# A change to a kernel

A Trainium2 kernel in Tile for eight cores. Each change is traced through the code before it is run; then its result is given, and at the end why.

## The inputs

From the reference program:

~~~python
D_MODEL = 1024
BATCH = 1
SEQ = 256
DEPTH = 2
HEAD_DIM = 64
ROPE_THETA = 10000.0
RMS_EPS = 1e-6
A_HEADS = 8
A_KV = 1
A_WINDOW = 128
A_QBLOCK = 128
B_HEADS = 8
B_KV = 2
CMP_LEN = 32
CMP_STRIDE = 16
CMP_HIDDEN = 256
SLC_LEN = 64
SLC_TOPN = 8
WIN_LEN = 512
B_QBLOCK = 128
FORCE_BONUS = 1e4
C_HEADS = 16
MOBA_BLOCK = 256
MOBA_TOPK = 3
C_QBLOCK = 32
A_QW = A_HEADS * HEAD_DIM
A_KVW = A_KV * HEAD_DIM
B_QW = B_HEADS * HEAD_DIM
B_KVW = B_KV * HEAD_DIM
B_GATEW = 3 * B_HEADS
C_W = C_HEADS * HEAD_DIM
EVEN_SIZES = (A_QW, A_KVW, A_KVW, A_QW, B_QW, B_KVW, B_KVW, B_KVW, B_KVW, B_KVW, B_KVW, B_GATEW, B_QW)
EVEN_WIDTH = A_QW + 2 * A_KVW + A_QW + B_QW + 6 * B_KVW + B_GATEW + B_QW
EVEN_OUT = A_QW + B_QW
ODD_SIZES = (C_W, C_W, C_W, C_W)
ODD_WIDTH = 4 * C_W
N_EVEN = (DEPTH + 1) // 2
N_ODD = DEPTH // 2
kernel_name = "hybrid_swa_nsa_moba_adaln_trunk"
_drawn_inputs = setup_float32
def setup_float32(seed: int = 0) -> dict:
    key = jax.random.key(0)
    ks = jax.random.split(key, 20)
    nrm = lambda k, shape, sc: jax.random.normal(k, shape, jnp.float32) * sc
    d = D_MODEL
    fl = CMP_LEN * HEAD_DIM
    return {
        "x": nrm(ks[0], (BATCH, SEQ, d), 1.0),
        "c": nrm(ks[1], (BATCH, d), 1.0),
        "w_ada": nrm(ks[2], (DEPTH, d, 3 * d), 0.5 * d ** -0.5),
        "b_ada": nrm(ks[3], (DEPTH, 3 * d), 0.01),
        "norm_g": 1.0 + nrm(ks[4], (DEPTH, d), 0.02),
        "w_in_even": nrm(ks[5], (N_EVEN, d, EVEN_WIDTH), d ** -0.5),
        "a_sinks": nrm(ks[6], (N_EVEN, A_HEADS), 0.5),
        "cmp_pe_k": nrm(ks[7], (N_EVEN, CMP_LEN, HEAD_DIM), 0.1),
        "cmp_w1_k": nrm(ks[8], (N_EVEN, fl, CMP_HIDDEN), fl ** -0.5),
        "cmp_w2_k": nrm(ks[9], (N_EVEN, CMP_HIDDEN, HEAD_DIM), CMP_HIDDEN ** -0.5),
        "cmp_pe_v": nrm(ks[10], (N_EVEN, CMP_LEN, HEAD_DIM), 0.1),
        "cmp_w1_v": nrm(ks[11], (N_EVEN, fl, CMP_HIDDEN), fl ** -0.5),
        "cmp_w2_v": nrm(ks[12], (N_EVEN, CMP_HIDDEN, HEAD_DIM), CMP_HIDDEN ** -0.5),
        "w_out_even": nrm(ks[13], (N_EVEN, EVEN_OUT, d), EVEN_OUT ** -0.5),
        "w_in_odd": nrm(ks[14], (N_ODD, d, ODD_WIDTH), d ** -0.5),
        "w_out_odd": nrm(ks[15], (N_ODD, C_W, d), C_W ** -0.5),
        "final_g": 1.0 + nrm(ks[16], (d,), 0.02),
    }
def setup_float32(seed=0):
    import zlib
    import numpy as np
    out = dict(_drawn_inputs(seed))
    spreads = {}
    factors = {'b_ada': 8.0,
     'norm_g': 8.0,
     'a_sinks': 8.0,
     'cmp_pe_k': 8.0,
     'cmp_w1_k': 4.694,
     'cmp_w2_k': 4.795,
     'cmp_pe_v': 8.0,
     'final_g': 2.865}
    for name, (base, spread) in spreads.items():
        noise = np.random.default_rng([zlib.crc32(name.encode()), seed]).standard_normal(out[name].shape)
        drawn = base * np.exp(spread * noise) if base else spread * noise
        out[name] = __import__('jax').numpy.asarray(drawn.astype(out[name].dtype))
    for name, factor in factors.items():
        out[name] = (out[name] * factor).astype(out[name].dtype)
    return out
def setup_inputs():
    return {k: jnp.asarray(v).astype(jnp.bfloat16) for k, v in setup_float32(0).items()}
~~~

## The kernel

This version passes the check below. Parts that the changes do not touch are left out, as marked.

~~~python
import numpy as np
import ml_dtypes
from concourse import mybir
import concourse.bass as bass
DT = mybir.dt
F32, F16, BF = DT.float32, DT.float16, DT.bfloat16
ALU = mybir.AluOpType
ACTF = mybir.ActivationFunctionType
AX = mybir.AxisListType
GROUPS = [list(range(8))]
NEG = -1e30
EPS = 1e-6
RB, RC, RSC = -3.3344550716194297, 4.9975207018395285, 7.091915587226941
NULL = -1e20
def _run(chains):
    heap = [(t, n, g) for n, (t, g) in enumerate(chains)]
    while heap:
        heap.sort(key=lambda e: (e[0], e[1]))
        t, n, g = heap.pop(0)
        try:
            heap.append((t + next(g), n, g))
        except StopIteration:
            pass
def input_shard_spec():
    cores = ("core_a", "core_b", "hbm")
# ... lines 26 to 55 left out
def kernel(tc, ins, outs):
# ... lines 57 to 65 left out
    with tc.sbuf_pool(name="sb", bufs=1) as sb, \
         tc.sbuf_pool(name="wk", bufs=2) as wk, \
         tc.psum_pool(name="pp", bufs=4) as pp, \
         tc.psum_pool(name="pt", bufs=2) as pt, \
         tc.psum_pool(name="pq", bufs=1) as pq, \
         tc.psum_pool(name="pw", bufs=1) as pw:
        def S(shape, dt, name):
            return sb.tile(shape, dt, name=name)
        def bank(pool, dt, name):
            n = 512 if dt == F32 else 1024
            tag = {id(pp): "pp", id(pt): "pt", id(pq): "pq"}[id(pool)]
            return pool.tile([128, n], dt, name=name, tag=tag)
        V, A, P, T = nc.vector, nc.scalar, nc.gpsimd, nc.tensor
        warm = pw.tile([128, 512], F32, name="warm")
# ... lines 80 to 86 left out
        def heat(n):
            for _ in range(n):
                T.matmul(warm[:], wsrc[:, 0:128], wsrc[:], start=True, stop=True)
        SYNC = mybir.DependencyInfo(mybir.DependencyClass.Sync, mybir.DependencyReason.SCHED_ONLY)
        gate = {}
        def gated(key, eng, fn):
            gate.setdefault(key, []).append((eng, fn))
        def release(key, after=None):
            trig = after
            for eng, fn in gate.pop(key, []):
                o, i_ = fn()
                d = eng.dma_start(out=o, in_=i_)
                tc.add_manual_dep(d.ins, (trig or cc.last_trigger).ins.name, SYNC, reason="loads behind the exchange")
# ... lines 100 to 104 left out
        def adasrc(l, h):
            return (wada[l][:, 4 * h:4 * h + 4, :],
                    ins["w_ada"][l, :, :].rearrange("(p k) c -> p k c", k=8)[:, 4 * h:4 * h + 4, :])
# ... lines 108 to 115 left out
        for i in range(2):
            sy.dma_start(out=x_sb[:, i, :], in_=ins["x"][0, 128 * i:128 * i + 128, :])
        A.activation(tanh0[:], wsrc[:, bass.ds(pida, 1)], ACTF.Tanh)
        w0 = S([128, 8, 387], BF, "w0")
        we = ins["w_in_even"]
# ... lines 121 to 124 left out
        def w0src(pos, n, off):
            return (w0[:, :, pos:pos + n], we[0, :, bass.ds(off, n)].rearrange("(k p) c -> p k c", p=128))
# ... lines 127 to 147 left out
        for h in range(2):
            gated("EK", sy, lambda h=h: adasrc(1, h))
        w1 = S([128, 8, 4, 128], BF, "w1")
        def w1src(j, a=0, b=8):
            return (w1[:, a:b, j, :],
                    ins["w_in_odd"][0, 128 * a:128 * b, bass.ds(pid * 128 + 1024 * j, 128)].rearrange("(k p) c -> p k c", p=128))
        for i, n in enumerate("kv"):
# ... lines 155 to 171 left out
        def rtab(t, i, u, a=0, b=64):
            return rope[:, t, i, a:b].unsqueeze(1).broadcast_to([128, u, b - a])
# ... lines 174 to 180 left out
        def rsqrt(y, parts, n):
            m = wk.tile([128, 1], F32, name="rq_m" + n)
            d = wk.tile([128, 8], F32, name="rq_d" + n)
            u = wk.tile([128, 1], F32, name="rq_u" + n)
            w = wk.tile([128, 1], F32, name="rq_w" + n)
            V.tensor_scalar(d[:], parts, RSC / 1024, RSC * EPS / 8, ALU.mult, ALU.add, accum_out=m[:])
            yield 200
            V.tensor_scalar(u[:].bitcast(DT.int32), m[:].bitcast(DT.int32), -0.5, 0x5F3759DF, ALU.mult, ALU.add)
            yield 200
            V.scalar_tensor_tensor(w[:], u[:], m[:], u[:], ALU.mult, ALU.mult)
            yield 200
            V.scalar_tensor_tensor(w[:], w[:], RB, w[:], ALU.add, ALU.mult)
            yield 200
            V.scalar_tensor_tensor(y, w[:], RC, u[:], ALU.add, ALU.mult)
            yield 200
            return m[:]
# ... lines 197 to 206 left out
        e2s = [S([128, 128], F16, f"e2s{i}") for i in range(2)]
        e2 = [S([128, 8, 128], F16, f"e2{i}") for i in range(2)]
        ess = [S([128, 1], F32, f"ess{i}") for i in range(2)]
        es = [S([128, 8, 1], F32, f"es{i}") for i in range(2)]
# ... lines 211 to 221 left out
        P.memset(g4[:], 1.0)
        va1 = S([128, 2, 2, 65], F16, "va1")
        P.memset(va1[:, :, :, 64:65], 1.0)
        E = mybir.EngineType
        bufs = [e0, f0, ec] + ek + e1 + e2 + es + e3 + e4 + et
        with tc.collective(replica_groups=GROUPS, sems=len(bufs), shared_outs=[b[:] for b in bufs]) as cc, \
             tc.manual_schedule(engines={E.PE, E.DVE, E.Activation, E.Pool}):
            sems = list(cc.sems)
            def gather(dst, src, pat="R p f -> S p R f"):
                s = sems.pop(0)
                n = cc.remote_dma_broadcast_einops(dst[:], src[:], remote_sem=s, repeat=pat)
                cc.wait_inc(s, n, acquire=[dst[:]])
            ct = S([128, 8], F32, "ct")
            A.activation(ct[:], c_sb[:], ACTF.Tanh, scale=0.5)
            V.tensor_scalar(ct[:], ct[:], 0.5, 0.5, ALU.mult, ALU.add)
            cf = S([128, 8], F32, "cf")
# ... lines 238 to 243 left out
            adap = {}
            def adamm(l, ks=range(8)):
                if ks[0] == 0:
                    adap[l] = bank(pp if l else pq, F32, f"ada{l}")
                ps = adap[l]
                for k in ks:
                    for j in range(3):
                        last["ada"] = T.matmul(ps[:, 2 * j:2 * j + 2], wada[l][:, k, 128 * j:128 * j + 128], ch[:, k, :],
                                 start=k == 0 and j == 0, stop=k == 7, skip_group_check=True)
            def adaout(l, dst):
                pv = adap[l][:, 0:6].rearrange("p (j t) -> p j t", t=2)
                tm = S([128, 3], F32, f"adat{l}")
                last["tm"] = V.tensor_tensor(tm[:], pv[:, :, 0], rc[:, 16 + 3 * l:19 + 3 * l], ALU.add)
                yield
                V.tensor_tensor(dst[:], pv[:, :, 1], tm[:], ALU.add)
            xt = S([128, 8, 256], BF, "xt")
            def xtr(i):
                for h in range(2):
                    ps = bank(pp if i else pt, BF, f"xt{i}{h}")
                    for k in range(4):
                        T.transpose(ps[:, 128 * k:128 * k + 128], x_sb[:, i, 512 * h + 128 * k:512 * h + 128 * k + 128], idb[:])
                    last["xt"] = (V.tensor_copy if h else A.copy)(xt[:, 4 * h:4 * h + 4, 128 * i:128 * i + 128],
                                                                  ps[:, 0:512].rearrange("p (k r) -> p k r", k=4))
            heat(8)
            rps = bank(pp, BF, "rps")
            T.transpose(rps[:, 0:22], rw[0:22, :], idb[0:22, 0:22])
            V.tensor_copy(rc[:], rps[:, 0:22])
            adamm(0)
            for _ in adaout(0, e0s):
                pass
            gather(e0, e0s)
            release("E0", last["tm"])
            xtr(0)
            xtr(1)
            gps0 = bank(pp, F32, "gram")
            for i in range(2):
                r = slice(128 * i, 128 * i + 128)
                for k in range(8):
                    T.matmul(gps0[:, r], xt[:, k, r], xt[:, k, r], start=k == 0 and i == 0, stop=k == 7, skip_group_check=True)
            ssx = S([128, 2], F32, "ssx")
            rs0 = S([128, 2], F32, "rs0")
# ... lines 285 to 314 left out
            def modulate(k):
                V.tensor_scalar(hh[:, k, :], xt[:, k, :], G0[:, 1, k:k + 1], None, ALU.mult)
                if k in (0, 2, 3, 5, 6):
                    A.activation(hl[:, k, :], xt[:, k, :], ACTF.Copy, scale=G0[:, 2, k:k + 1])
                elif k in (4, 7):
                    P.tensor_scalar(hl[:, k, :], xt[:, k, :], G0[:, 2, k:k + 1], None, ALU.mult)
                else:
                    V.tensor_scalar(hl[:, k, :], xt[:, k, :], G0[:, 2, k:k + 1], None, ALU.mult)
# ... lines 323 to 327 left out
            for _ in rq0:
                pass
            swb = S([128, 387], F32, "swb")
            swp = bank(pq, F32, "swp")
            for k in range(8):
                T.matmul(swp[:, 0:128], sh0[:, k:k + 1].broadcast_to([128, 128]), w0[:, k, 0:128], start=k == 0, stop=k == 7)
            pk = bank(pp, F32, "pk")
            pqq = bank(pp, F32, "pqq")
            def proj(p, lo, hi, ks=range(8), each=None):
                n = hi - lo
                for k in ks:
                    for i in range(2):
                        for h in (hh, hl):
                            T.matmul(p[:, n * i:n * i + n], h[:, k, 128 * i:128 * i + 128], w0[:, k, lo:hi],
                                     start=k == 0 and i == 0 and h is hh, stop=k == 7 and h is hl, skip_group_check=True)
            proj(pk, 0, 128)
            A.copy(swb[:, 0:128], swp[:, 0:128])
            proj(pqq, 128, 256, range(6))
            hz = S([128, 8, 256], F16, "hz")
            for k in range(8):
                if k in (1, 4, 7):
                    P.tensor_scalar(hz[:, k, :], xt[:, k, :], G0[:, 0, k:k + 1], None, ALU.mult)
                else:
                    A.activation(hz[:, k, :], xt[:, k, :], ACTF.Copy, scale=G0[:, 0, k:k + 1])
            swq = bank(pp, F32, "swq")
            for k in range(8):
                T.matmul(swq[:, 0:128], sh0[:, k:k + 1].broadcast_to([128, 128]), w0[:, k, 128:256], start=k == 0, stop=k == 7)
# ... lines 355 to 361 left out
            def kchain(i):
# ... lines 363 to 377 left out
                yield 350
                tk = bank(pq if i else pt, F16, f"tk{i}")
                T.transpose(tk[:, 0:128], skk[:, i, :], idh[:])
                ekc[i] = V.tensor_copy(eks[i][:, 0:128], tk[:, 0:128])
                yield 1
            rps2 = bank(pt, BF, "rps2")
            T.transpose(rps2[:, 0:54], rw[:], idb[0:54, 0:54])
            peT = S([128, 32], BF, "peT")
# ... lines 386 to 396 left out
            release("EK", ekc[0])
            swz = bank(pp, F32, "swz")
            for k in range(8):
                T.matmul(swz[:, 0:131], sh0[:, k:k + 1].broadcast_to([128, 128]), w0[:, k, 256:387], start=k == 0, stop=k == 7)
            A.copy(swb[:, 256:387], swz[:, 0:131])
            pz = bank(pp, F32, "pz")
            for k in range(8):
                for i in range(2):
                    T.matmul(pz[:, 131 * i:131 * i + 131], hz[:, k, 128 * i:128 * i + 128], w0[:, k, 256:387],
                             start=k == 0 and i == 0, stop=k == 7, skip_group_check=True)
            hp = bank(pq, F32, "hp")
            for n in range(2):
                for m in range(16):
                    T.matmul(hp[64 * n:64 * n + 64, 0:15], w1c[:, n, m, :],
                             peT[:, 16 * n + m:16 * n + m + 1].broadcast_to([128, 15]),
                             start=m == 0, stop=False, skip_group_check=True)
            own = S([128, 5], F32, "own")
            gate0, gate1, G1 = own[:, 0:1], own[:, 1:2], own[:, 4:5]
            sh1 = S([128, 8], F16, "sh1")
            st = S([128, 2, 2, 192], F16, "st")
            TQ = S([128, 2, 4, 128], F16, "TQ")
            prq = S([128, 2, 2, 64], F32, "prq")
            tqs = []
            def tqcopy(i):
                A.activation(TQ[:, i].rearrange("p u d -> p (u d)"), tqs[i][:, 0:512], ACTF.Copy, scale=0.125)
            for i in range(2):
                V.scalar_tensor_tensor(prq[:, i].rearrange("p u d -> p (u d)"), pqq[:, 128 * i:128 * i + 128],
# ... lines 424 to 427 left out
            dg0 = S([128, 128], F32, "dg0")
            A.activation(dg0[:], idf, ACTF.Copy, scale=gate0)
            gr0 = S([128, 128], F32, "gr0")
            wo0g = S([128, 8, 128], F16, "wo0g")
            def qrope(i):
                q1 = wk.tile([128, 2, 64], F32, name="q1")
                q2 = wk.tile([128, 2, 64], F32, name="q2")
                qr = wk.tile([128, 2, 64], F32, name="qr")
                P.tensor_tensor(q1[:], prq[:, i], rtab(0, i, 2), ALU.mult)
                V.tensor_tensor(q2[:, :, 0:32], prq[:, i, :, 32:64], rtab(1, i, 2, 0, 32), ALU.mult)
                V.tensor_tensor(q2[:, :, 32:64], prq[:, i, :, 0:32], rtab(1, i, 2, 32, 64), ALU.mult)
                V.tensor_tensor(qr[:], q1[:], q2[:], ALU.add)
                qrs.append(qr)
            def qhilo(i):
                V.tensor_copy(st[:, i, :, 0:64], qrs[i][:])
                yield 1
                V.tensor_copy(st[:, i, :, 128:192], qrs[i][:])
                V.tensor_tensor(st[:, i, :, 64:128], qrs[i][:], st[:, i, :, 0:64], ALU.subtract)
                yield 1
            def qtr(i):
                ps = bank(pt, F16, f"tq0{i}")
                for n, (u, o) in enumerate([(0, 0), (0, 64), (1, 0), (1, 64)]):
                    T.transpose(ps[:, 128 * n:128 * n + 128], st[:, i, u, o:o + 128], idh[:])
                tqs.append(ps)
# ... lines 452 to 459 left out
            def zevac():
                for i in range(2):
                    A.activation(prz[:, i, :], pz[:, 131 * i:131 * i + 131], ACTF.Copy, scale=rs0[:, i:i + 1])
            def zadd():
                P.tensor_tensor(prz[:], prz[:], swb[:, 256:387].unsqueeze(1).broadcast_to([128, 2, 131]), ALU.add)
            def ztanh():
                A.activation(ez[:], prz[:], ACTF.Tanh, scale=0.5)
            def zgate_a():
                P.tensor_scalar(ez[:], ez[:], 0.5, 0.5, ALU.mult, ALU.add)
                P.tensor_copy(g4[:, :, 0:3], ez[:, :, 128:131])
            def zgate_b():
                P.tensor_tensor(sz[:].rearrange("p i b d -> p i (b d)"), prz[:, :, 0:128], ez[:, :, 0:128], ALU.mult)
            shb = S([128, 512], F16, "shb")
            wog = S([128, 8, 128], F16, "wog")
            cTs = [S([128, 128], F16, f"cT{n}") for n in range(2)]
# ... lines 475 to 484 left out
            zadd()
            vps = bank(pt, F16, "vps")
            q0 = qhilo(0)
            for _ in q0:
                pass
            heat(2)
            qtr(0)
# ... lines 492 to 500 left out
            def hidden(n):
                for m in range(16):
                    T.matmul(hp[64 * n:64 * n + 64, 0:15], w1c[:, n, m, :], cTs[n][:, m:m + 113:8],
                             start=False, stop=m == 15, skip_group_check=True)
            hidden(0)
            hidden(1)
            g0p = bank(pt, F32, "g0p")
            T.matmul(g0p[:, 0:128], onesf[:], dg0[:], start=True, stop=True)
            st0 = [{}, {}]
            x1 = S([128, 2, 128], F32, "x1")
            rs1 = S([128, 2], F32, "rs1")
            qkT = [S([128, 256], F16, f"qkT{i}") for i in range(2)]
            F = {}
            def outmm(i):
                yp = yp0s[i]
                for r in range(8):
                    T.matmul(yp[:, 0:128], wo0g[:, r, :], e1[i][:, r, :], start=False, stop=r == 7, skip_group_check=True)
                return yp
            def resid0(i):
                yp0s[i] = yp = bank(pp, F32, f"yp{i}")
                T.matmul(yp[:, 0:128], idb[:], xt[:, bass.ds(pidt, 1), 128 * i:128 * i + 128].rearrange("p o f -> p (o f)"),
                         start=True, stop=False, skip_group_check=True)
            yp0s = {}
            def scoreS(i):
                nk = 128 * (i + 1)
                st0[i]["S"] = sS = bank(pp, F32, f"sS{i}")
                st0[i]["sv3"] = sv3 = sS[:, 0:2 * nk].rearrange("p (b k) -> p b k", b=2)
                for kb in (range(i, -1, -1)):
                    o = sv3[:, :, 128 * kb:128 * kb + 128]
                    if kb == i:
                        T.matmul(o, idb[:], mdiag2, start=True, stop=False, skip_group_check=True)
                    for t in range(2):
                        T.matmul(o, TQ[:, i, 2 + t, :], ek[kb][:, bass.ds(sq4 + 2, 2), 0:128],
                                 start=False, stop=t == 1, skip_group_check=True)
                st0[i]["nm"] = wk.tile([128, 3], F32, name="nm")
                st0[i]["pr"] = wk.tile([128, 3, 256], F16, name="pr")
                st0[i]["esk"] = wk.tile([128, 1], F32, name="esk")
            def scoreA(i):
                st0[i]["A"] = sA = bank(pp, F32, f"sA{i}")
                first = True
                for kb in range(i + 1):
                    o = slice(128 * kb, 128 * kb + 128)
                    T.matmul(sA[:, o], idb[:], mdiag if kb == i else mprev, start=first, stop=False, skip_group_check=True)
                    first = False
                    for t in range(2):
                        T.matmul(sA[:, o], TQ[:, i, t, :], ek[kb][:, 0, 0:128], start=False, stop=t == 1, skip_group_check=True)
            def redS(i):
                V.tensor_reduce(st0[i]["nm"][:, 0:2], st0[i]["sv3"], AX.X, ALU.max, negate=True)
            def redA(i):
                nm = st0[i]["nm"]
                V.tensor_reduce(nm[:, 2:3], st0[i]["A"][:, 0:128 * (i + 1)], AX.X, ALU.max, negate=True)
                V.tensor_scalar(nm[:, 2:3], nm[:, 2:3], snkf[:, 1:2], None, ALU.min)
            def expS(i):
                for b in range(2):
                    A.activation(st0[i]["pr"][:, b, 0:128 * (i + 1)], st0[i]["sv3"][:, b, :], ACTF.Exp, bias=st0[i]["nm"][:, b:b + 1])
            def expA(i):
                nm = st0[i]["nm"]
                A.activation(st0[i]["pr"][:, 2, 0:128 * (i + 1)], st0[i]["A"][:, 0:128 * (i + 1)], ACTF.Exp, bias=nm[:, 2:3])
                A.activation(st0[i]["esk"][:], nm[:, 2:3], ACTF.Exp, bias=snkf[:, 0:1])
            def ptr(i, bs, pool=pt):
                if "pT" not in st0[i]:
                    st0[i]["pT"] = wk.tile([128, 6, 128], F16, name="pT")
                tp = bank(pool, F16, f"tp{i}{bs[0]}")
                for b in bs:
                    st0[i]["tp", b] = (tp, bs[0])
                    for kb in range(i + 1):
                        n = (b - bs[0]) * (i + 1) + kb
                        T.transpose(tp[:, 128 * n:128 * n + 128], st0[i]["pr"][:, b, 128 * kb:128 * kb + 128], idh[:])
            def pcopy(i, e, lo, hi):
                nk = 128 * (i + 1)
                tp, b0 = st0[i]["tp", lo]
                e(st0[i]["pT"][:, lo * (i + 1):hi * (i + 1), :].rearrange("p k q -> p (k q)"), tp[:, nk * (lo - b0):nk * (hi - b0)])
            def pvmm(i):
                st0[i]["pv"] = pv = bank(pp, F32, f"pv{i}")
                for b in range(3):
                    for kb in range(i + 1):
                        v = ek[kb][:, 0, 128:193] if b == 2 else \
                            ek[kb][:, bass.ds(sq4 + 2 + b, 1), 128:193].rearrange("p o f -> p (o f)")
                        T.matmul(pv[:, 65 * b:65 * b + 65], st0[i]["pT"][:, b * (i + 1) + kb, :], v,
                                 start=b == 0 and kb == 0, stop=kb == i, skip_group_check=True)
            def norm_a(i):
                for _ in norm_a1(i):
                    pass
            def norm_a1(i):
                pvv = st0[i]["pv"][:, 0:195].rearrange("p (b d) -> p b d", b=3)
                st0[i]["den"] = den = wk.tile([128, 3], F32, name="den")
                V.tensor_copy(den[:, 0:2], pvv[:, 0:2, 64])
                V.tensor_tensor(den[:, 2:3], pvv[:, 2, 64:65], st0[i]["esk"][:], ALU.add)
                yield
                V.reciprocal(den[:], den[:])
                yield
                V.tensor_tensor(den[:], den[:], g4[:, i, 1:4], ALU.mult)
            def norm_b(i):
                for _ in norm_b1(i):
                    pass
            def norm_b1(i):
                pvv = st0[i]["pv"][:, 0:195].rearrange("p (b d) -> p b d", b=3)
                den = st0[i]["den"]
                st0[i]["ob"] = ob = wk.tile([128, 128], F16, name="ob")
                st0[i]["o3"] = o3 = wk.tile([128, 3, 64], F32, name="o3")
                V.tensor_tensor(o3[:, 0:3:2, :], pvv[:, 0:3:2, 0:64], den[:, 0:3:2].unsqueeze(2).broadcast_to([128, 2, 64]), ALU.mult)
                yield
                V.scalar_tensor_tensor(o3[:, 1, :], pvv[:, 1, 0:64], den[:, 1:2], o3[:, 0, :], ALU.mult, ALU.add)
                V.tensor_tensor(ob[:, 64:128], o3[:, 2, :], sz[:, i, 1], ALU.mult)
            def fin1(i):
                o3 = st0[i]["o3"]
                V.scalar_tensor_tensor(o3[:, 1, :], pcv[:, i, 0:64], dc[:, i:i + 1], o3[:, 1, :], ALU.mult, ALU.add)
                yield
                ob = st0[i]["ob"]
                V.tensor_tensor(ob[:, 0:64], o3[:, 1, :], sz[:, i, 0], ALU.mult)
                op = bank(pt, F16, f"op{i}")
                T.transpose(op[:, 0:128], ob[:], idh[:])
                yield
                A.copy(e1s[i][:], op[:, 0:128])
                gather(e1[i], e1s[i])
            qrope(1)
            A.activation(hu[:], hp[:, 0:15], ACTF.Square)
            for _ in qhilo(1):
                pass
            V.scalar_tensor_tensor(hu[:], hu[:], 1.0 / 0.044715, hp[:, 0:15], ALU.add, ALU.mult)
            A.activation(hu[:], hu[:], ACTF.Tanh, scale=0.7978845608028654 * 0.044715)
            ztanh()
            zgate_a()
            zgate_b()
            A.copy(gr0[:], g0p[:, 0:128])
            scoreS(0)
            qtr(1)
            scoreA(0)
            tqcopy(1)
            V.scalar_tensor_tensor(hx[:], hu[:], 1.0, hp[:, 0:15], ALU.add, ALU.mult)
            V.tensor_scalar(hg[:, 0, :], hx[:], 0.5, None, ALU.mult)
            V.scalar_tensor_tensor(hg[:, 1, :], hx[:], 0.5, hg[:, 0, :], ALU.mult, ALU.subtract)
            kp = bank(pq, F32, "kp")
            for t in range(2):
                T.matmul(kp[0:64, 0:15], w2c[0:64, :], hg[0:64, t, :], start=t == 0, stop=t == 1, skip_group_check=True)
            T.matmul(kp[0:15, 64:128], hg[64:128, 0, :], w2c[64:128, :], start=True, stop=True, skip_group_check=True)
            adamm(1, range(4))
            V.tensor_copy(ecs[0:64, 0:15], kp[0:64, 0:15])
            V.tensor_copy(ecs[0:15, 16:80], kp[0:15, 64:128])
            ecl = V.tensor_tensor(ecs[64:128, 0:15], kp[0:64, 0:15], ecs[0:64, 0:15], ALU.subtract)
            gather(ec, ecs)
            release("EC", ecl)
            redS(0)
            scoreS(1)
            scoreA(1)
            redA(0)
            redS(1)
            redA(1)
            expS(0)
            expA(0)
            ptr(0, (0, 1, 2))
            pcopy(0, V.tensor_copy, 0, 3)
            expS(1)
            for r in range(8):
                P.tensor_tensor(wo0g[:, r, :], wo0[:, r, :], gr0[:], ALU.mult)
            sC = bank(pq, F32, "sC")
            T.matmul(sC[:, 0:32], idb[:], mcmp, start=True, stop=False, skip_group_check=True)
            for i in range(2):
                for t in range(2):
                    for r in range(4):
                        T.matmul(sC[:, 16 * i:16 * i + 16], TQ[:, i, 2 + t, :],
                                 ec[:, bass.ds(sq4 + r, 1), 0:16].rearrange("p o f -> p (o f)"),
                                 start=False, stop=t == 1 and r == 3, skip_group_check=True)
            heat(1)
            pvmm(0)
            V.tensor_reduce(nmc[:], sC[:, 0:32].rearrange("p (i c) -> p i c", i=2), AX.X, ALU.max, negate=True)
            for i in range(2):
                A.activation(pc[:, 16 * i:16 * i + 16], sC[:, 16 * i:16 * i + 16], ACTF.Exp, bias=nmc[:, i:i + 1])
            expA(1)
            na0 = norm_a1(0)
            next(na0)
            next(na0)
            tpc = bank(pt, F16, "tpc")
            for i in range(2):
                T.transpose(tpc[0:16, 128 * i:128 * i + 128], pc[:, 16 * i:16 * i + 16], idh[:])
            ptr(1, (0, 1))
            ptr(1, (2,), pp)
            pcopy(1, A.copy, 0, 2)
            pcopy(1, A.copy, 2, 3)
            V.tensor_copy(pcT[:], tpc[0:16, 0:256])
            next(na0, None)
            norm_b(0)
            pvc = bank(pq, F32, "pvc")
            for i in range(2):
                for r in range(4):
                    T.matmul(pvc[:, 65 * i:65 * i + 65], pcT[:, 128 * i:128 * i + 128],
                             ec[0:16, bass.ds(sq4 + r, 1), 16:81].rearrange("p o f -> p (o f)"),
                             start=i == 0 and r == 0, stop=r == 3, skip_group_check=True)
            pcv = pvc[:, 0:130].rearrange("p (i d) -> p i d", i=2)
            adamm(1, range(4, 8))
            pvmm(1)
            shc = S([128, 4], F16, "shc")
            def shmm():
                sp = bank(pt, F32, "shcp")
                for j in range(4):
                    for k in range(8):
                        T.matmul(sp[:, j:j + 1], w1[:, k, j, :], sh1[:, k:k + 1],
                                 start=k == 0 and j == 0, stop=k == 7, skip_group_check=True)
                return sp
            def shrow():
                sp = bank(pp, F32, "shp")
                for j in range(4):
                    T.matmul(sp[:, 128 * j:128 * j + 128], shc[:, j:j + 1].broadcast_to([128, 128]), idh[:],
                             start=j == 0, stop=True, skip_group_check=True)
                return sp
            heat(3)
            na = norm_a1(1)
            V.reciprocal(dc[:], pcv[:, :, 64])
            V.tensor_tensor(dc[:], dc[:], g4[:, :, 0], ALU.mult)
            ao = adaout(1, f0s)
            next(ao)
            f0v = fin1(0)
            next(f0v)
            next(ao, None)
            gather(f0, f0s)
            next(na)
            next(f0v)
            next(na)
            resid0(0)
            resid0(1)
            heat(2)
            next(f0v, None)
            next(na, None)
            f0f = f0[:].rearrange("p r j -> p (r j)")
            nb = norm_b1(1)
            next(nb)
            V.tensor_copy(sh1[:], f0f[:, 0:8])
            for _ in nb:
                pass
            f1v = fin1(1)
            next(f1v)
            scp = shmm()
            next(f1v)
            next(f1v, None)
            A.copy(shc[:], scp[:, 0:4])
            yps = [outmm(0)]
            for t in range(2):
                P.tensor_scalar(rq[:, t, :, 0, :], rope[:, t], 0.125, None, ALU.mult)
                P.tensor_copy(rq[:, t, :, 1, :], rope[:, t])
            V.tensor_copy(own[:, 2:3], f0f[:, bass.ds(pidv + 8, 1)])
            V.scalar_tensor_tensor(G1, own[:, 2:3], 1.0, own[:, 3:4], ALU.add, ALU.mult)
            V.tensor_copy(own[:, 1:2], f0f[:, bass.ds(pidv + 16, 1)])
            dg = S([128, 128], F32, "dg")
            V.tensor_scalar(dg[:], idf, gate1, None, ALU.mult)
            gr = S([128, 128], F32, "gr")
            def outp0(i):
                yp = yps[i]
                e2op = V.tensor_scalar(e2s[i][:], yp[:, 0:128], G1, None, ALU.mult)
                gather(e2[i], e2s[i])
                sqb = wk.tile([128, 128], BF, name="sqb")
                A.activation(sqb[:], yp[:, 0:128], ACTF.Square)
                A.copy(x1[:, i, :], yp[:, 0:128])
                sqs.append(sqb)
                return e2op
            def sumsq(i):
                sqb = sqs[i]
                ssp = bank(pq, F32, f"ssp{i}")
                T.matmul(ssp[:, 0:1], sqb[:], onesb[:], start=True, stop=True)
                op = A.copy(ess[i][:], ssp[:, 0:1])
                gather(es[i], ess[i])
                return op
            sqs = []
            outp0(0)
            shp = shrow()
            gps = bank(pt, F32, "gps")
            T.matmul(gps[:, 0:128], onesf[:], dg[:], start=True, stop=True)
            heat(2)
            sumsq(0)
            A.copy(gr[:], gps[:, 0:128])
            yps.append(outmm(1))
            outp0(1)
            pjs = [bank(pp, F32, f"pj{i}") for i in range(2)]
            ms = {}
            L = [{}, {}]
            qes = [S([128, 4, 64], F16, f"qe{i}") for i in range(2)]
            t1s = [S([128, 4, 64], F16, f"u1{i}") for i in range(2)]
            t2s = [S([128, 4, 64], F16, f"u2{i}") for i in range(2)]
            qks = [S([128, 256], F16, f"qk{i}") for i in range(2)]
            def rs(i):
                ms[i] = yield from rsqrt(rs1[:, i:i + 1], es[i][:].rearrange("p r o -> p (r o)"), "y")
            def inproj(i, ks):
                for k in ks:
                    T.matmul(pjs[i][:], e2[i][:, k, :], w1[:, k].rearrange("p j c -> p (j c)"), start=k == 0, stop=False, skip_group_check=True)
            def evac(i):
                V.scalar_tensor_tensor(qes[i][:].rearrange("p u d -> p (u d)"), pjs[i][:, 0:256], rs1[:, i:i + 1],
                                       shb[:, 0:256], ALU.mult, ALU.add)
            def shift(i):
                L[i]["sd"] = sd = wk.tile([128, 1], F32, name="sd")
                V.scalar_tensor_tensor(sd[:], ms[i], 1.0 / RSC, rs1[:, i:i + 1], ALU.mult, ALU.mult)
                dgs = wk.tile([128, 128], F16, name="dgs")
                A.activation(dgs[:], idh[:], ACTF.Copy, scale=sd[:])
                L[i]["dgs"] = dgs
            def shiftmm(i):
                dgs = L[i]["dgs"]
                T.matmul(pjs[i][:, 256:512], dgs[:], shb[:, 256:512], start=False, stop=True, skip_group_check=True)
            def rope1(i):
                qe, t1, t2 = qes[i], t1s[i], t2s[i]
                V.tensor_tensor(t1[:].rearrange("p (t u) d -> p t u d", t=2), qe[:].rearrange("p (t u) d -> p t u d", t=2),
                                rq[:, 0, i].unsqueeze(2).broadcast_to([128, 2, 2, 64]), ALU.mult)
                yield 200
                for a in (0, 32):
                    V.tensor_tensor(t2[:, :, a:a + 32].rearrange("p (t u) d -> p t u d", t=2),
                                    qe[:, :, 32 - a:64 - a].rearrange("p (t u) d -> p t u d", t=2),
                                    rq[:, 1, i, :, a:a + 32].unsqueeze(2).broadcast_to([128, 2, 2, 32]), ALU.mult)
                    yield 200
            def ropesum(i):
                V.tensor_tensor(qks[i][:].rearrange("p (u d) -> p u d", u=4), t1s[i][:], t2s[i][:], ALU.add)
            def qktr(i):
                qps = bank(pt, F16, f"qt{i}")
                for h in (1, 0):
                    T.transpose(qps[:, 128 * h:128 * h + 128], qks[i][:, 128 * h:128 * h + 128], idh[:])
                V.tensor_copy(qkT[i][:], qps[:, 0:256])
            def wogpart(rr):
                for r in rr:
                    P.tensor_tensor(wog[:, r, :], wo1[:, r, :], gr[:], ALU.mult)
            def vz(i):
                pj, sc = pjs[i], rs1[:, i:i + 1]
                L[i]["p1"] = p1 = wk.tile([128, 128], F32, name="p1")
                A.activation(va1[:, i, :, 0:64], pj[:, 256:384].rearrange("p (h d) -> p h d", h=2), ACTF.Copy, scale=sc)
                A.activation(p1[:], pj[:, 384:512], ACTF.Copy, scale=sc)
            def silu1(i):
                p1 = L[i]["p1"]
                ez = wk.tile([128, 128], F32, name="ez1")
                L[i]["sz"] = sz1 = wk.tile([128, 128], F32, name="sz1")
                A.activation(ez[:], p1[:], ACTF.Tanh, scale=0.5)
                P.tensor_scalar(ez[:], ez[:], 0.5, 0.5, ALU.mult, ALU.add)
                P.tensor_tensor(sz1[:], p1[:], ez[:], ALU.mult)
            def score1(i, pools):
                nk = 128 * (i + 1)
                ss = L[i]["s"] = []
                for h in range(2):
                    s = bank(pools[h], F32, f"s1{i}{h}")
                    T.matmul(s[:, nk - 128:nk], idb[:], mdiag, start=True, stop=False, skip_group_check=True)
                    ss.append(s)
                for h in range(2):
                    p = slice(64 * h, 64 * h + 64)
                    s = ss[h]
                    for kb in range(i + 1):
                        T.matmul(s[:, 128 * kb:128 * kb + 128], qkT[i][p, 0:128], qkT[kb][p, 128:256],
                                 start=False, stop=True, skip_group_check=True)
            def red1(i):
                L[i]["nm"] = nm = wk.tile([128, 2], F32, name="nm1")
                for h in range(2):
                    V.tensor_reduce(nm[:, h:h + 1], L[i]["s"][h][:, 0:128 * (i + 1)], AX.X, ALU.max, negate=True)
            def exp1(i):
                nk = 128 * (i + 1)
                L[i]["pr"] = pr = wk.tile([128, 2, 256], F16, name="pr1")
                for h in range(2):
                    A.activation(pr[:, h, 0:nk], L[i]["s"][h][:, 0:nk], ACTF.Exp, bias=L[i]["nm"][:, h:h + 1])
            def ptr1(i, h, e):
                nk = 128 * (i + 1)
                if h == 0:
                    L[i]["pT"] = wk.tile([128, 4, 128], F16, name="pT1")
                tp = bank(pt, F16, f"tq{i}{h}")
                for kb in range(i + 1):
                    T.transpose(tp[:, 128 * kb:128 * kb + 128], L[i]["pr"][:, h, 128 * kb:128 * kb + 128], idh[:])
                e(L[i]["pT"][:, h * (i + 1):(h + 1) * (i + 1), :].rearrange("p k q -> p (k q)"), tp[:, 0:nk])
            def pv1(i):
                L[i]["pv"] = pv = bank(pp, F32, f"pw{i}")
                for h in range(2):
                    for kb in range(i + 1):
                        T.matmul(pv[:, 65 * h:65 * h + 65], L[i]["pT"][:, h * (i + 1) + kb, :], va1[:, kb, h, :],
                                 start=h == 0 and kb == 0, stop=kb == i, skip_group_check=True)
            def o1(i):
                pvv = L[i]["pv"][:, 0:130].rearrange("p (b d) -> p b d", b=2)
                den = wk.tile([128, 2], F32, name="den1")
                V.reciprocal(den[:], pvv[:, :, 64])
                L[i]["o2"] = o2 = wk.tile([128, 128], F16, name="o2")
                for h in range(2):
                    V.scalar_tensor_tensor(o2[:, 64 * h:64 * h + 64], pvv[:, h, 0:64], den[:, h:h + 1],
                                           L[i]["sz"][:, 64 * h:64 * h + 64], ALU.mult, ALU.mult)
            def send1(i):
                op = bank(pt, F16, f"oq{i}")
                T.transpose(op[:, 0:128], L[i]["o2"][:], idh[:])
                A.copy(e3s[i][:], op[:, 0:128])
                gather(e3[i], e3s[i])
            inproj(0, range(3))
            release("E2", sumsq(1))
            A.copy(shb[:], shp[:])
            inproj(0, range(3, 8))
            _run([(0, rs(0))])
            shift(0)
            r1 = rs(1)
            next(r1)
            next(r1)
            evac(0)
            rp0 = rope1(0)
            for _ in range(3):
                next(r1, None)
                next(rp0)
            wogpart(range(3))
            inproj(1, range(8))
            next(r1, None)
            shift(1)
            ropesum(0)
            evac(1)
            qktr(0)
            shiftmm(0)
            heat(1)
            shiftmm(1)
            vz(0)
            score1(0, (pp, pp))
            for _ in rope1(1):
                pass
            ropesum(1)
            vz(1)
            wogpart(range(3, 6))
            silu1(0)
            silu1(1)
            wogpart(range(6, 8))
            red1(0)
            heat(1)
            qktr(1)
            exp1(0)
            score1(1, (pp, pp))
            ptr1(0, 0, A.copy)
            red1(1)
            ptr1(0, 1, A.copy)
            heat(2)
            pv1(0)
            exp1(1)
            o1(0)
            ptr1(1, 0, A.copy)
            ptr1(1, 1, V.tensor_copy)
            yqs = []
            def resid1(i):
                yqs.append(bank(pp, F32, f"y1{i}"))
                T.matmul(yqs[i][:, 0:128], x1[:, i, :], idf, start=True, stop=False, skip_group_check=True)
            resid1(0)
            send1(0)
            pv1(1)
            resid1(1)
            heat(2)
            o1(1)
            send1(1)
            def tail(i):
                yq = yqs[i]
                for r in range(8):
                    T.matmul(yq[:, 0:128], e3[i][:, r, :], wog[:, r, :], start=False, stop=r == 7, skip_group_check=True)
                s2 = wk.tile([128, 128], F32, name="s2")
                A.activation(s2[:], yq[:, 0:128], ACTF.Square, accum_out=ets[i][:])
            def tail2(i):
                V.tensor_tensor(e4s[i][:], yqs[i][:, 0:128], fg[:], ALU.mult)
                gather(et[i], ets[i])
                gather(e4[i], e4s[i])
            rf = [S([128, 1], F32, f"rf{i}") for i in range(2)]
            fo = [S([128, 8, 128], BF, f"fo{i}") for i in range(2)]
            def rsf(i):
                yield from rsqrt(rf[i][:], et[i][:].rearrange("p r o -> p (r o)"), "z")
            def store(i):
                sy.dma_start(out=out[0, 128 * i:128 * i + 128, :], in_=fo[i][:].rearrange("p r c -> p (r c)"))
            tail(0)
            tail2(0)
            r0 = rsf(0)
            next(r0)
            next(r0)
            tail(1)
            next(r0)
            tail2(1)
            next(r0)
            next(r0, None)
            A.activation(fo[0][:, 4:8, :], e4[0][:, 4:8, :], ACTF.Copy, scale=rf[0][:])
            r1 = rsf(1)
            for h in range(2):
                next(r1)
                V.tensor_scalar(fo[0][:, 2 * h:2 * h + 2, :], e4[0][:, 2 * h:2 * h + 2, :], rf[0][:], None, ALU.mult)
            store(0)
            for _ in r1:
                pass
            A.activation(fo[1][:, 6:8, :], e4[1][:, 6:8, :], ACTF.Copy, scale=rf[1][:])
            for a, b, h in ((0, 4, 0), (4, 6, 1)):
                V.tensor_scalar(fo[1][:, a:b, :], e4[1][:, a:b, :], rf[1][:], None, ALU.mult)
                sy.dma_start(out=out[0, 128:256, 512 * h:512 * h + 512],
                             in_=fo[1][:, 4 * h:4 * h + 4, :].rearrange("p r c -> p (r c)"))
~~~

## The check

Each version is built for the chip and then run in the instruction-level simulator with its race detector on. The run must end, and the outputs must be finite and agree with the reference within bounds. A version can fail by a data race, a semaphore race, a deadlock, NaN or inf, wrong values, a read of memory that it has not written, or a refusal by the build. The simulator fills memory that was never written with NaN and refuses most reads of bytes that still belong to an earlier tile. Tile gives a tile its slot at its first write; tiles of one tag take their slots in the order in which the code first writes them, while other ready work may be reordered; a deadlock over slots is found when the kernel is built. The race detector takes semaphore waits and drains, with what follows from them, as order. Queue order serves between TensorE's matmuls and transposes, except in the row-tile case below; on another engine it does not order a compute instruction's write after an earlier compute instruction's read, whatever the distance. It also counts as data races, when nothing orders them, two engines on one PSUM bank and 32-partition quadrant, reads included; two matmuls from different row tiles of one tiling mode into one bank and quadrant; and two Pool instructions in which different Q7 cores both read or both write the same 16 partitions, the cores being counted from each operand's start partition. A wait on an engine's compute instruction covers its earlier compute instructions. Most reads of SBUF or PSUM bytes last written under another tensor's name are refused, padding included.

## Change 1, to the kernel above

~~~diff
--- before.py
+++ after.py
@@ -769,7 +769,9 @@
             A.copy(gr[:], gps[:, 0:128])
             yps.append(outmm(1))
             outp0(1)
-            pjs = [bank(pp, F32, f"pj{i}") for i in range(2)]
+            pj0, pj1a, pj1b = (bank(pp, F32, f"pj{n}") for n in range(3))
+            qkp = [pj0[:, 0:256], pj1a[:, 0:256]]
+            vzp = [pj0[:, 256:512], pj1b[:, 0:256]]
             ms = {}
             L = [{}, {}]
             qes = [S([128, 4, 64], F16, f"qe{i}") for i in range(2)]
@@ -778,11 +780,11 @@
             qks = [S([128, 256], F16, f"qk{i}") for i in range(2)]
             def rs(i):
                 ms[i] = yield from rsqrt(rs1[:, i:i + 1], es[i][:].rearrange("p r o -> p (r o)"), "y")
-            def inproj(i, ks):
+            def inproj(i, o, a, b, ks):
                 for k in ks:
-                    T.matmul(pjs[i][:], e2[i][:, k, :], w1[:, k].rearrange("p j c -> p (j c)"), start=k == 0, stop=False, skip_group_check=True)
+                    T.matmul(o, e2[i][:, k, :], w1[:, k, a:b].rearrange("p j c -> p (j c)"), start=k == 0, stop=False, skip_group_check=True)
             def evac(i):
-                V.scalar_tensor_tensor(qes[i][:].rearrange("p u d -> p (u d)"), pjs[i][:, 0:256], rs1[:, i:i + 1],
+                V.scalar_tensor_tensor(qes[i][:].rearrange("p u d -> p (u d)"), qkp[i], rs1[:, i:i + 1],
                                        shb[:, 0:256], ALU.mult, ALU.add)
             def shift(i):
                 L[i]["sd"] = sd = wk.tile([128, 1], F32, name="sd")
@@ -792,7 +794,7 @@
                 L[i]["dgs"] = dgs
             def shiftmm(i):
                 dgs = L[i]["dgs"]
-                T.matmul(pjs[i][:, 256:512], dgs[:], shb[:, 256:512], start=False, stop=True, skip_group_check=True)
+                T.matmul(vzp[i], dgs[:], shb[:, 256:512], start=False, stop=True, skip_group_check=True)
             def rope1(i):
                 qe, t1, t2 = qes[i], t1s[i], t2s[i]
                 V.tensor_tensor(t1[:].rearrange("p (t u) d -> p t u d", t=2), qe[:].rearrange("p (t u) d -> p t u d", t=2),
@@ -806,18 +808,19 @@
             def ropesum(i):
                 V.tensor_tensor(qks[i][:].rearrange("p (u d) -> p u d", u=4), t1s[i][:], t2s[i][:], ALU.add)
             def qktr(i):
-                qps = bank(pt, F16, f"qt{i}")
+                L[i]["qps"] = qps = bank(pt, F16, f"qt{i}")
                 for h in (1, 0):
                     T.transpose(qps[:, 128 * h:128 * h + 128], qks[i][:, 128 * h:128 * h + 128], idh[:])
-                V.tensor_copy(qkT[i][:], qps[:, 0:256])
+            def qkcopy(i):
+                V.tensor_copy(qkT[i][:], L[i]["qps"][:, 0:256])
             def wogpart(rr):
                 for r in rr:
                     P.tensor_tensor(wog[:, r, :], wo1[:, r, :], gr[:], ALU.mult)
             def vz(i):
-                pj, sc = pjs[i], rs1[:, i:i + 1]
+                pj, sc = vzp[i], rs1[:, i:i + 1]
                 L[i]["p1"] = p1 = wk.tile([128, 128], F32, name="p1")
-                A.activation(va1[:, i, :, 0:64], pj[:, 256:384].rearrange("p (h d) -> p h d", h=2), ACTF.Copy, scale=sc)
-                A.activation(p1[:], pj[:, 384:512], ACTF.Copy, scale=sc)
+                A.activation(va1[:, i, :, 0:64], pj[:, 0:128].rearrange("p (h d) -> p h d", h=2), ACTF.Copy, scale=sc)
+                A.activation(p1[:], pj[:, 128:256], ACTF.Copy, scale=sc)
             def silu1(i):
                 p1 = L[i]["p1"]
                 ez = wk.tile([128, 128], F32, name="ez1")
@@ -874,36 +877,41 @@
                 T.transpose(op[:, 0:128], L[i]["o2"][:], idh[:])
                 A.copy(e3s[i][:], op[:, 0:128])
                 gather(e3[i], e3s[i])
-            inproj(0, range(3))
+            inproj(0, pj0[:], 0, 4, range(3))
             release("E2", sumsq(1))
             A.copy(shb[:], shp[:])
-            inproj(0, range(3, 8))
+            inproj(0, pj0[:], 0, 4, range(3, 8))
             _run([(0, rs(0))])
             shift(0)
+            shiftmm(0)
             r1 = rs(1)
+            for _ in range(3):
+                next(r1)
+            evac(0)
+            vz(0)
             next(r1)
-            next(r1)
-            evac(0)
+            inproj(1, qkp[1], 0, 2, range(8))
             rp0 = rope1(0)
-            for _ in range(3):
-                next(r1, None)
-                next(rp0)
+            next(rp0)
+            for _ in r1:
+                pass
+            shift(1)
+            next(rp0)
+            next(rp0)
             wogpart(range(3))
-            inproj(1, range(8))
-            next(r1, None)
-            shift(1)
+            evac(1)
             ropesum(0)
-            evac(1)
+            inproj(1, vzp[1], 2, 4, range(6))
             qktr(0)
-            shiftmm(0)
+            inproj(1, vzp[1], 2, 4, range(6, 8))
+            shiftmm(1)
             heat(1)
-            shiftmm(1)
-            vz(0)
-            score1(0, (pp, pp))
+            vz(1)
+            score1(0, (pp, pq))
             for _ in rope1(1):
                 pass
+            qkcopy(0)
             ropesum(1)
-            vz(1)
             wogpart(range(3, 6))
             silu1(0)
             silu1(1)
@@ -911,6 +919,7 @@
             red1(0)
             heat(1)
             qktr(1)
+            qkcopy(1)
             exp1(0)
             score1(1, (pp, pp))
             ptr1(0, 0, A.copy)
~~~

### Trace

1. Hunks in order.
   - Hunk 1: the two `pj{i}` tiles become three pp tiles, `pj0`, `pj1a`, `pj1b`. The views are `qkp` (first 256 columns of `pj0` and `pj1a`) and `vzp` (`pj0[:, 256:512]`, `pj1b[:, 0:256]`).
   - Hunk 2: `inproj(i, o, a, b, ks)` takes an output and a range of w1's j axis. `evac` reads `qkp[i]`.
   - Hunk 3: `shiftmm` writes `vzp[i]`.
   - Hunk 4: `qktr` keeps its pt tile in `L[i]["qps"]`, and its copy into `qkT[i]` moves to `qkcopy(i)`. `vz` indexes `vzp[i]` from 0.
   - Hunk 5: the main order changes. `shiftmm(0)` and `vz(0)` come earlier, block 1's projection is split, `score1(0, (pp, pq))` is used, and `qkcopy(0)` stands after `rope1(1)`.
   - Hunk 6: `qkcopy(1)` follows `qktr(1)`.

2. Hunk 1, space. The pools hold 4 + 2 + 1 + 1 = 8 banks, and no pool grows. A new tag is not made, because `bank` fixes the tag to "pp". SBUF gains nothing.

3. Hunk 1, pp slots. Does the third tile lead to a wait on a later instruction?
   - First writes in order, from `pv1`: pv1, yp0, yp1, shp, pj0, pj1a, pj1b, s100, s110, s111, pw0, y10, pw1, y11.
   - Four slots in rotation: pj0 follows pv1, last read in `norm_b1(1)`. pj1a follows yp0, last read in `outp0(0)`. pj1b follows yp1, last read in `outp0(1)`. s100 follows shp, last read by `A.copy(shb[:], shp[:])`. All of those stand earlier in the code.
   - s110 follows pj0, whose readers `evac(0)` and `vz(0)` are earlier. s111 follows pj1a, read by `evac(1)`, which is earlier. pw0 follows pj1b, read by `vz(1)`, which is earlier.
   - y10 follows s100, read by `exp1(0)`. pw1 follows s110 and y11 follows s111, both read by `exp1(1)`, which precedes `resid1(0)` and `pv1(1)`. No cycle appears among these.

4. The pq slot. `s101` is now in pq and follows `ssp1`. Its reader, `A.copy(ess[i][:], ssp[:, 0:1])` in `sumsq(1)`, stands before all the projections of block 1. No later pq tile is taken. This closes.

5. Hunk 2, accumulation flags. `inproj(0, pj0[:], 0, 4, range(3))` has `start` at k = 0 over the full 512 columns, the same width as before. k = 3 to 7 and then `shiftmm(0)` add with `start=False`. For block 1, `inproj(1, qkp[1], 0, 2, range(8))` starts in the pj1a bank. `inproj(1, vzp[1], 2, 4, range(6))` starts in the pj1b bank, then k = 6, 7 and `shiftmm(1)` add.
   - Could the second `start` clear the first group's bits? The Trainium skill's PSUM page says that a first matmul clears the 2 KiB bank of its output. The two groups lie in different banks, so neither touches the other.
   - Shapes: `w1[:, k, 0:2]` gives [128, 256] against an output of 256 columns, and `w1[:, k, 2:4]` gives the v and z columns. Both match.

6. Hunk 3 and the `vz` indices. `shb[:, 256:512]` is 256 wide, as is `vzp[i]`. In `vz`, 0:128 of `vzp` is the former 256:384 and 128:256 is the former 384:512. For block 0, `pj0[:, 256:512][:, 0:128]` is columns 256 to 383. The numbers agree.

7. Hunk 5, the generators. `rsqrt` yields five times.
   - `r1`: three `next`, then one after `vz(0)`, which makes four. `for _ in r1` takes the fifth and ends, so `ms[1]` is set before `shift(1)`.
   - `rope1(0)` yields three times: after t1, after a = 0 and after a = 32. The three `next(rp0)` issue all three writes before `ropesum(0)`, and `evac(0)` stands before the first. `evac(1)` comes after `r1` has finished and after block 1's first group. Both close.
   - `shiftmm(0)` reads `dgs` from `shift(0)` and `shb` from the `A.copy`, both earlier.

8. `evac(0)` on Vector and `vz(0)` on Scalar both read the pj0 bank. Is that a bank conflict? They are accesses to one tile, and same-bank accesses of two engines within a tensor are serialized by the dependency tracker. This closes.

9. Hunk 4 with hunk 5: who writes `qkT[0]` before its first read? The printed order after the change is:
   - `qktr(0)`: two transposes into `qps`, and nothing else now.
   - `inproj(1, vzp[1], 2, 4, range(6, 8))`, `shiftmm(1)`, `heat(1)`, `vz(1)`.
   - `score1(0, (pp, pq))`.
   - `for _ in rope1(1)`.
   - `qkcopy(0)`: `V.tensor_copy(qkT[i][:], L[i]["qps"][:, 0:256])`.

   In `score1(0, ...)` the first h = 0 trip with kb = 0 is `T.matmul(s[:, 0:128], qkT[0][0:64, 0:128], qkT[0][0:64, 128:256], ...)`. The h = 1 trip reads partitions 64 to 127 of the same tile. Both are issued before the copy.

10. Does another writer fill `qkT[0]`? The tile is made by `qkT = [S([128, 256], F16, f"qkT{i}") for i in range(2)]`. No lines are left out after that definition. Its only writer in the printed lines is the tensor_copy, now in `qkcopy`. It is not a gather destination either. The `bufs` list is closed before the tile exists.

11. Could the dependency tracking order the matmul after the copy? Dependencies are taken from the access history in code order. The matmul meets no earlier write, and the later copy is at most ordered after the matmul as a write after a read. Under `manual_schedule`, PE and DVE keep the written order, and the copy sits on another engine, with nothing that makes the matmul wait for it. The tile also receives its slot only at its first write, which is this later copy. So the matmul reads bytes never written under that name, on every schedule.

12. The remaining places. `qkcopy(1)` follows `qktr(1)` and precedes `score1(1, (pp, pp))`, so `qkT[1]` and by then `qkT[0]` are written for that call. In pt, qt0 follows the scp/gps tiles, and its reader `qkcopy(0)` precedes qt1's reader and the `tq00` transposes in code order. tq00 and tq01 then reuse qt0 and qt1 after both copies. No slot deadlock appears.

13. Weighing. The banks, flags, indices, generators and slots hold. One fault is certain: `score1(0)` reads `qkT[0]` ahead of its only write in `qkcopy(0)`. NaN in the scores would be a consequence, but the unwritten read itself is met first, whether the build or the simulator reports it. The forecast is a read of memory that was never written.

Verdict before the run: it reads memory that it has not written, or goes out of bounds (chance of passing: 2 in 100).

### Result

The version read memory that it had not written, or went out of bounds.

~~~text
concourse.bass_interp.WorkerFailure: Worker process crashed during simulation: 1 (exit code 1), 2 (exit code 1), 3 (exit code 1), 4 (exit code 1), 5 (exit code 1), 6 (exit code 1), 7 (exit code 1), 8 (exit code 1)
Worker 1 raised RuntimeError: Attempt to read data for sbuf tensor qkT0_645 (id: 117) accessed memory that's uninitialized
(The other workers' errors are in this exception's `raised`, and on stderr.)
~~~

## Trying a fix

Step 9 found this fault. The message's `qkT0_645` is `qkT[0]`, read by `score1(0, (pp, pq))` before `qkcopy(0)`. The repair must put that copy between `qktr(0)` and `score1(0, ...)`; directly before the score keeps the split from `qktr`.

~~~diff
--- before.py
+++ after.py
@@ -908,8 +908,8 @@
             heat(1)
             vz(1)
+            qkcopy(0)
             score1(0, (pp, pq))
             for _ in rope1(1):
                 pass
-            qkcopy(0)
             ropesum(1)
             wogpart(range(3, 6))
~~~

`qkT[0]` is written in full, 256 columns on 128 partitions, before both heads' matmuls read it, and `qkT[1]` already has its copy before `score1(1, (pp, pp))`. The copy needs only `qps`, filled by `qktr(0)`, so no wait cycle arises. The bank and slot counts stay as changed. The remaining risk is a fault that the first one hid in the split projection or in `s101` on the single pq slot; both traced clean. Chance of passing: 90 in 100.

The patched version passed the check.

The run confirms that the patched version passes the check; it was not run on a chip. The patch cures the fault, since both heads' matmuls now meet an earlier write of `qkT[0]`. It gives up the copy's place behind `rope1(1)`: those Vector instructions now queue after it, and so also after the transposes of `qktr(0)`, for which the copy waits. The rest of the change stands. `qkcopy(1)` already precedes `score1(1, (pp, pp))`, so no second place needs mending.

## Why change 1 failed

The deciding rule comes from the code and from Tile's dependency model: a read is ordered after the writes traced before it, so a later copy cannot feed it. In the kernel before the change, the copy was the last line of `qktr(0)`, ahead of `score1(0, (pp, pp))`, which protected the matmuls.

A chip would be harmed too: nothing makes TensorE wait for VectorE's copy, so the scores would use whatever those SBUF bytes held (not run).

The trace in hindsight. The forecast was right, and by the real cause. Steps 9 to 11 decided it.

Step 12 says of one slot: "qt0 follows the scp/gps tiles". The pt first writes run `shcp`, `op1`, `gps`, `qt0`, `qt1` over two slots. `op1` was last read by `A.copy(e1s[i][:], op[:, 0:128])` in `fin1(1)`, `shcp` by `A.copy(shc[:], scp[:, 0:4])` and `gps` by `A.copy(gr[:], gps[:, 0:128])`, all earlier in the code, so the conclusion stands.

The patched version keeps the three `pj` tiles, the pq score bank and the split projection, which settles the doubts of steps 3 to 8 for the check. No second fault showed.

To carry over. When a change moves the write of a tile, for instance by splitting an evacuation copy out of its helper, find each reader of the bytes written and confirm that the write still stands before the first of them in code order, for each block index separately.
